# A change to a kernel

A Trainium2 kernel in raw Bass. Each change is traced through the code before it is run; then its result is given, and at the end why.

## The inputs

From the reference program:

~~~python
D_MODEL = 1024
BATCH = 1
SEQ = 256
DEPTH = 1
GRID_W = 64
EPS = 1e-6
GLA_HEADS = 4
GLA_DK = 64
GLA_DV = 128
GLA_RANK = 16
GLA_NORMALIZER = 16.0
GLA_CHUNK = 64
ATT_HEADS = 8
ATT_KV_HEADS = 2
ATT_DH = 64
Q_BLOCK = 128
ROPE_THETA = 10000.0
N_EXPERTS = 32
TOP_K = 4
D_FF = D_MODEL
SWIGLU_ALPHA = 1.702
SWIGLU_LIMIT = 7.0
EXPERT_BLOCK = 256
GLA_QK = GLA_HEADS * GLA_DK
GLA_V = GLA_HEADS * GLA_DV
ATT_Q = ATT_HEADS * ATT_DH
ATT_KV = ATT_KV_HEADS * ATT_DH
D_MIX = GLA_V + ATT_Q
IN_SPLITS = (GLA_QK, GLA_QK, GLA_V, GLA_V, GLA_RANK, GLA_RANK, ATT_Q, ATT_KV, ATT_KV)
D_IN = GLA_QK * 2 + GLA_V * 2 + GLA_RANK * 2 + ATT_Q + ATT_KV * 2
kernel_name = "hybrid_gla_axialgqa_moe_encoder"
_drawn_inputs = setup_inputs
def setup_inputs(seed: int = 0) -> dict:
    key = jax.random.key(seed)
    ks = jax.random.split(key, 20)
    f32 = jnp.float32
    L = DEPTH
    def nrm(k, shape, scale):
        return jax.random.normal(k, shape, f32) * scale
    def gain(k, shape):
        return 1.0 + 0.05 * jax.random.normal(k, shape, f32)
    return {
        "x": nrm(ks[0], (BATCH, SEQ, D_MODEL), 1.0),
        "mix_norm_g": gain(ks[1], (L, D_MODEL)),
        "w_in": nrm(ks[2], (L, D_MODEL, D_IN), D_MODEL ** -0.5),
        "w_gate_f": nrm(ks[3], (L, GLA_RANK, GLA_QK), GLA_RANK ** -0.5),
        "b_gate_f": nrm(ks[4], (L, GLA_QK), 0.1),
        "w_gate_b": nrm(ks[5], (L, GLA_RANK, GLA_QK), GLA_RANK ** -0.5),
        "b_gate_b": nrm(ks[6], (L, GLA_QK), 0.1),
        "gla_head_g": gain(ks[7], (L, GLA_DV)),
        "q_norm_g": gain(ks[8], (L, ATT_DH)),
        "k_norm_g": gain(ks[9], (L, ATT_DH)),
        "w_out": nrm(ks[10], (L, D_MIX, D_MODEL), D_MIX ** -0.5),
        "ffn_norm_g": gain(ks[11], (L, D_MODEL)),
        "w_router": nrm(ks[12], (L, D_MODEL, N_EXPERTS), D_MODEL ** -0.5),
        "b_router": nrm(ks[13], (L, N_EXPERTS), 0.01),
        "w1": nrm(ks[14], (L, N_EXPERTS, D_MODEL, 2 * D_FF), D_MODEL ** -0.5),
        "b1": nrm(ks[15], (L, N_EXPERTS, 2 * D_FF), 0.02),
        "w2": nrm(ks[16], (L, N_EXPERTS, D_FF, D_MODEL), D_FF ** -0.5),
        "b2": nrm(ks[17], (L, N_EXPERTS, D_MODEL), 0.02),
        "final_norm_g": gain(ks[18], (D_MODEL,)),
    }
def setup_inputs(seed=0):
    import zlib
    import numpy as np
    out = dict(_drawn_inputs(seed))
    spreads = {}
    factors = {'q_norm_g': 4.03, 'k_norm_g': 3.393, 'b1': 5.42, 'b2': 6.244}
    for name, (base, spread) in spreads.items():
        noise = np.random.default_rng([zlib.crc32(name.encode()), seed]).standard_normal(out[name].shape)
        drawn = base * np.exp(spread * noise) if base else spread * noise
        out[name] = __import__('jax').numpy.asarray(drawn.astype(out[name].dtype))
    for name, factor in factors.items():
        out[name] = (out[name] * factor).astype(out[name].dtype)
    return out
~~~

## The kernel

This version passes the check below. Parts that the changes do not touch are left out, as marked.

~~~python
from contextlib import ExitStack
import numpy as np
import concourse.bass as bass
from concourse import mybir
F32 = mybir.dt.float32
I32 = mybir.dt.int32
U32 = mybir.dt.uint32
BF16 = mybir.dt.bfloat16
ALU = mybir.AluOpType
ACT = mybir.ActivationFunctionType
AX = mybir.AxisListType
P = 128
SEQ = 256
TILES = SEQ // P
D = 1024
KD = D // P
EPS = 1e-6
GRID_W = 64
GLA_HEADS, DK, DV, RANK, CHUNK = 4, 64, 128, 16, 64
GLA_NORMALIZER = 16.0
CHUNKS = SEQ // CHUNK
HEADS, KV_HEADS, DH = 8, 2, 64
ROPE_THETA = 10000.0
EXPERTS, TOP_K, FF = 32, 4, 1024
PARTS = 3
ALPHA, LIMIT = 1.702, 7.0
# ... lines 27 to 36 left out
CAP = 64
GROUPS = P // CAP
ROUNDS = SEQ // CAP
FG = FF // GROUPS
SUB = FG // P
SLOTS = 8
SLOT = 4096
B_ROWS = PARTS * EXPERTS
CONSTS = 4
LATE = 2
SENTINEL = 3e38
WORK = 14080
# ... lines 49 to 56 stand in the diff
W2_CHUNKS = FF // (W2_ROWS * P)
PER_EXPERT = W1_CHUNKS + W2_CHUNKS
# ... lines 59 to 71 stand in the diff
    p = np.arange(P)
    ident = np.eye(P)
    slots = np.tile(np.arange(1, CAP + 1), (P, GROUPS))
# ... lines 75 to 78 left out
    before = as_bf16_pairs(p[:, None] < p[None, :])
# ... lines 80 to 93 left out
def encoder_layer(nc, x, w_in, w_out, w_router, w1, b1, w2, b2, gate_w, columns, rows, final_g,
                  c_keep, c_front, later, split, out):
    ctx = ExitStack()
    with ctx:
        def sb(name, shape, dt=F32):
            return ctx.enter_context(nc.sbuf_tensor(name, shape, dt))[tuple(slice(None) for _ in shape)]
        def sem(name):
            return ctx.enter_context(nc.semaphore(name))
        ring = sb("ring", [P, SLOTS * SLOT])
# ... lines 103 to 105 left out
        ident, slots = ckeep[:, 0:P], ckeep[:, P:2 * P]
# ... lines 107 to 109 left out
        biases = sb("biases", [P, D])
# ... lines 111 to 114 left out
        gated = wr_sb.rearrange("p k e -> p (k e)").rearrange("p (t c) -> p t c", c=P)
# ... lines 116 to 120 left out
        work = sb("work", [P, WORK])
        class Carve:
            def __init__(self, base, start=0):
                self.base, self.at = base, start
            def __call__(self, *shape):
                n = int(np.prod(shape))
                piece = self.base[:, self.at:self.at + n]
                self.at += n
                if len(shape) == 2:
                    piece = piece.rearrange("p (a b) -> p a b", b=shape[1])
                elif len(shape) == 3:
                    piece = piece.rearrange("p (a b c) -> p a b c", b=shape[1], c=shape[2])
                return piece
# ... lines 134 to 175 left out
        scratch = Carve(ring, 5 * SLOT)
        gA, gM, gB, gX = (scratch(4, SEQ) for _ in range(4))
        decayed = Carve(ring, KD * D_IN)
# ... lines 179 to 185 stand in the diff
        at_split = KD * SEQ + (OUTSIDE - 1) * SLOT
        early_rows = [tok.rearrange("p t d -> p (t d)"), work[:, at_split:at_split + SLOT // W1_ROWS]]
        back = Carve(work)
        chosen = back(TILES * EXPERTS // 2).bitcast(BF16).rearrange("p (t e) -> p t e", e=EXPERTS)
        weight = back(TILES, EXPERTS)
        rank_t = back(TILES, TABLE)
        gate_t = back(TILES, TABLE)
        onehot = back(TILES, CAP)
        gatedT = back(TILES, P)
        xg = back(KD * CAP)
        res = back(D // GROUPS)
        assert back.at <= KD * SEQ
        back = Carve(work, at_split + SLOT // W1_ROWS)
        at_glu = back.at
        glu = back(FG)
        lin = back(FG)
        rows_sb = glu
        part_sb = back(TILES, P)
        gateT = part_sb.rearrange("p t c -> p (t c)")
# ... lines 205 to 215 stand in the diff
            gv_sb gr_sb gr_sig swish_done sg_done qkT_ps qkT_sb
            score_ps nmax_done prob_done prob_normed probT_ps probT_a probT_v attT_ps attT_sb att_used
            backward_ps mix_ps mix_a mix_done ogla_ps ogla_sq ogla_var ogla_rstd ogla_sb
            glaT_ps glaT_v glaT_a h_ps h_done hsq var2 rstd2 hT_ps hT_v hT_a
# ... lines 220 to 232 stand in the diff
        MIX = (2, 5)
# ... lines 234 to 246 stand in the diff
        def row_of(chunk, r, width):
            return chunk[r] if isinstance(chunk, list) else chunk[:, r * width:(r + 1) * width]
        @block.sync
        def _(sp):
            sp.dma_start(h[:, 0, :], x[0:P, :]).then_inc(S.x0_in, 16)
            sp.dma_start(h[:, 1, :], x[P:SEQ, :]).then_inc(S.x1_in, 16)
            for k in range(KD):
                sp.dma_start(w_in_sb[:, k, :], w_in[k * P:(k + 1) * P, :]).then_inc(win_in[k], 16)
# ... lines 255 to 265 left out
            for u in range(W1_RUN):
                for r in range(W1_RUN):
                    sp.dma_start(ffn_pairs[u * P // W1_RUN:(u + 1) * P // W1_RUN, r:KD:W1_RUN],
                                 columns[r:P:W1_RUN, KD + u:2 * KD:W1_RUN],
                                 allow_slow_non_contiguous=True).then_inc(S.pairs_in, 16)
            for kv in range(KV_HEADS):
                sp.dma_start(w_out_att[kv * DH:(kv + 1) * DH, :, :],
                             w_out[GLA_V + kv * 4 * DH:GLA_V + (kv + 1) * 4 * DH, :].rearrange("(b p) n -> p b n", p=DH))\
                    .then_inc(S.w_out_att_in, 16)
            sp.dma_start(w_out_gla, w_out[0:GLA_V, :].rearrange("(k p) n -> p k n", p=P)).then_inc(S.w_out_gla_in, 16)
            def rows_of(e, r):
                if r < W1_CHUNKS:
                    return w1[e].rearrange("(c p r) n -> c p (r n)", p=P, r=W1_RUN)[r // PAIR]
# ... lines 279 to 289 stand in the diff
            def load_early(i):
                load(early[i], early_in[i], EARLY[i] // PER_EXPERT, EARLY[i] % PER_EXPERT)
            def load_split(i):
                e, r = divmod(EARLY[i], PER_EXPERT)
                assert r < W1_CHUNKS
                n = SLOT // W1_ROWS
                for j in range(W1_ROWS):
                    at = r % PAIR * SLOT + j * n
# ... lines 298 to 305 left out
            sp.wait_ge(S.ogla_ps, 1)
            for i in range(OUTSIDE - 1):
                load_early(i)
            sp.wait_ge(S.att_used, 1)
            first_ring(6)
            sp.wait_ge(S.glaT_ps, TILES)
            load_split(OUTSIDE - 1)
            sp.wait_ge(S.h_ps, 2 * TILES)
# ... lines 314 to 348 stand in the diff
                    sp.dma_start(out[0:P, 0:512], tok[:, 0, 0:512]).then_inc(S.stored, 16)
                sp.wait_ge(S.fin_v, t + 1)
                sp.dma_start(out[t * P:(t + 1) * P, 512:D], tok[:, t, 512:D]).then_inc(S.stored, 16)
            sp.wait_ge(S.stored, 16 * 2 * TILES)
        @block.gpsimd
        def _(pool):
# ... lines 355 to 372 left out
            pool.wait_ge(S.const_in, 16 * CONSTS)
            pool.wait_ge(S.swish_done, TILES)
            sg8 = sg.rearrange("p t (h d) -> p (t h) d", d=DV)
            pool.tensor_tensor(sg8, sg8, head_g.rearrange("p (o d) -> p o d", o=1).broadcast_to([P, TILES * GLA_HEADS, DV]),
                               ALU.mult).then_inc(S.sg_done, 1)
            pool.wait_ge(S.ogla_var, 1)
            rsqrt(stat[:, 56:64], stat[:, 48:56], 8).then_inc(S.ogla_rstd, 1)
# ... lines 380 to 385 stand in the diff
        @block.scalar
        def _(act):
            act.dma_start(col, columns).then_inc(S.col_in, 16)
            act.wait_ge(S.x0_in, 16)
            nc.scalar.activation(rot.rearrange("p a b -> p (a b)")[:, 0:D], h[:, 0, :], ACT.Square,
                                 accum_out=stat[:, 0:1]).then_inc(S.sq_done, 1)
            act.wait_ge(S.col_in, 16)
            for k in (2, 3, 6, 7):
                act.wait_ge(S.xT_ps, k // 2 + 1)
                nc.scalar.activation(turned[:, k, :], bank[7][:, (k % 2) * SEQ:(k % 2 + 1) * SEQ], ACT.Copy,
                                     scale=mix_g[:, k:k + 1]).then_inc(S.xT_a, 1)
# ... lines 397 to 399 left out
            def query_out(t):
                nc.scalar.activation(raw[:, t, 0:ATT_Q].rearrange("p (b k d) -> p k b d", k=KV_HEADS, d=DH),
                                     bank[3 + t][:, :].rearrange("p (k b d) -> p k b d", k=KV_HEADS, d=DH), ACT.Copy,
                                     scale=stat[:, 4 + t:5 + t]).then_inc(S.raw_sb, 1)
            act.wait_ge(S.pass1, 2)
            query_out(0)
            for t in range(TILES):
                inv = stat[:, 4 + t:5 + t]
                nc.scalar.activation(raw[:, t, ATT_Q:QK], bank[0][:, t * SEQ:t * SEQ + ATT_KV], ACT.Copy,
                                     scale=inv).then_inc(S.raw_sb, 1)
                nc.scalar.activation(av[:, t, :], bank[0][:, t * SEQ + ATT_KV:(t + 1) * SEQ], ACT.Copy,
                                     scale=inv).then_inc(S.raw_sb, 1)
# ... lines 412 to 505 left out
            act.wait_ge(S.gathered, 1)
            nc.scalar.activation(rows_sb[:, SEQ:2 * SEQ], bank[6][:, 0:SEQ], ACT.Copy).then_inc(S.rows_done, 1)
            def rows_out(n):
# ... lines 509 to 514 stand in the diff
                rows_out(n + 1)
                act.wait_ge(S.hidT_ps, n + 1)
                nc.scalar.activation(hidT, bank[5][:, :].rearrange("p (s q) -> p s q", q=P), ACT.Copy)\
                    .then_inc(S.hidT_sb, 1)
                act.wait_ge(S.gatedT_ps, n + 1)
                nc.scalar.activation(gatedT, bank[7][:, 0:SEQ].rearrange("p (t q) -> p t q", q=P), ACT.Copy)\
# ... lines 521 to 548 stand in the diff
                                     accum_out=stat[:, 8 + i:9 + i]).then_inc(S.ysq, 1)
            act.wait_ge(S.combined, rounds * (TILES * EXPERTS) + (TILES * (EXPERTS - 1) + 1))
            square_y(0)
            square_y(1)
            act.wait_ge(S.combined, rounds * (TILES * EXPERTS) + (TILES * (EXPERTS - 1) + 2))
# ... lines 554 to 562 left out
        def _(dve):
# ... lines 564 to 590 left out
            def part_of(i, n=1):
                rows_ = slice(i * EXPERTS, (i + n) * EXPERTS)
                return nc.vector.tensor_copy(b1_parts[rows_, :], b1_wide[rows_, :])
            def rest_of(i):
                rows_ = slice(i * EXPERTS, (i + 1) * EXPERTS)
# ... lines 596 to 798 left out
            def bias_select(n):
                nc.vector.tensor_scalar(sel, slots[0:B_ROWS, 0:CAP], 0.0, pick[0:B_ROWS, bass.ds(n, 1)], ALU.mult, ALU.add)\
                    .then_inc(S.sel_ready, 1)
# ... lines 802 to 856 left out
            def later_rounds():
# ... lines 858 to 864 left out
                for r in range(1, ROUNDS):
                    last = nc.vector.tensor_scalar(stat[0:1, 12 + r:13 + r], stat[0:1, 12:13], CAP * r + 0.5, None, ALU.is_gt)
                step(last)
                step(nc.vector.tensor_reduce(stat[0:1, 16:17], stat[0:1, 13:12 + ROUNDS], AX.X, ALU.add))
                nc.vector.tensor_copy(extra[0:1, 0:1], stat[0:1, 16:17]).then_inc(S.extra_done, 1)
            def gather_mask(n):
                for t in range(TILES):
# ... lines 872 to 881 stand in the diff
                dve.wait_ge(S.half_gathered, 1)
                nc.vector.tensor_copy(rows_sb[:, 0:SEQ], bank[3][:, 0:SEQ]).then_inc(S.half_rows, 1)
            def half_out(half, b):
                n = KD // 2
                runs = W1_RUN // GROUPS
                dve.wait_ge((S.half_turned, S.turned_ps)[half], 1)
                nc.vector.tensor_tensor(xg[:, half * n * CAP:(half + 1) * n * CAP].rearrange("p (j r c) -> p j r c", j=GROUPS, c=CAP),
# ... lines 889 to 900 stand in the diff
                nc.vector.tensor_scalar(glu, bank[2][:, :], LIMIT, None, ALU.min).then_inc(S.glu_ready, 1)
                nc.vector.tensor_scalar(lin, bank[5][:, :], LIMIT, -LIMIT, ALU.min, ALU.max).then_inc(S.dve_step, 1)
                dve.wait_ge(S.dve_step, n * 2 + (base + 1))
                nc.vector.scalar_tensor_tensor(lin, lin, 1.0, glu, ALU.add, ALU.mult).then_inc(S.dve_step, 1)
# ... lines 905 to 911 stand in the diff
            half_rows_out()
# ... lines 913 to 915 left out
            later_rounds()
# ... lines 917 to 948 stand in the diff
            def mean_y(t):
                nc.vector.tensor_tensor(stat[:, t:t + 1], stat[:, 8 + 2 * t:9 + 2 * t], stat[:, 9 + 2 * t:10 + 2 * t], ALU.add)\
                    .then_inc(S.ysum, 1)
                dve.wait_ge(S.ysum, t + 1)
                mean_eps(stat[:, 2 + t:3 + t], stat[:, t:t + 1], D).then_inc(S.var3, 1)
            def scaled(t):
# ... lines 955 to 961 stand in the diff
            dve.wait_ge(S.ysq, 2)
# ... lines 963 to 970 left out
        def _(pe):
            mm = nc.tensor.matmul
# ... lines 973 to 1223 left out
            def of_group(columns_, g, j):
                n = W2_RUN // GROUPS
                return columns_[:, g * FF:(g + 1) * FF].rearrange("p (m r) -> p m r", r=W2_RUN)[:, :, j * n:(j + 1) * n]
            def start_hidden(n):
                pe.wait_ge(S.sel_ready, n + 1)
                for g in range(2):
                    for j in range(GROUPS):
                        mm(bank[(2, 5)[g]][j * CAP:(j + 1) * CAP, :], sel, of_group(b1_parts, g, j),
                           start=True, stop=False, skip_group_check=True)
# ... lines 1233 to 1258 left out
            def add_row(i):
                t, nb = divmod(i, 2)
# ... lines 1261 to 1265 left out
            RUNS = W1_RUN // GROUPS
# ... lines 1267 to 1275 left out
            def turn_first(half):
                pe.wait_ge((S.half_rows, S.rows_done)[half], 1)
                apart = rows_sb[:, half * RUNS * P:(half + 1) * RUNS * P].rearrange("p (m r) -> p m r", r=RUNS)
# ... lines 1279 to 1281 left out
            def gather(n):
                pe.wait_ge(S.onehot_ready, n + 1)
                pe.wait_ge(S.xg_ready, n)
                if not isinstance(n, int) or n >= 2:
                    pe.wait_ge(S.res_ready, n - 1)
                for t in range(TILES):
                    for j in range(GROUPS):
# ... lines 1289 to 1312 stand in the diff
                    if c in EARLY:
                        i = EARLY.index(c)
                        pe.wait_ge(early_in[i], 16 if i < OUTSIDE - 1 else 16 * W1_ROWS)
                        return early[i] if i < OUTSIDE - 1 else early_rows
                    s = ring_slot(c)
# ... lines 1318 to 1364 stand in the diff
                    start_hidden(n)
                    pe.wait_ge(S.xg_ready, n + 1)
# ... lines 1367 to 1444 stand in the diff
    from concourse.bass_utils import run_bass_kernel_spmd
# ... lines 1446 to 1451 left out
    rows = np.concatenate([np.asarray(v).reshape(-1) for v in (q_norm_g, k_norm_g, gla_head_g, b_router)])
# ... lines 1453 to 1482 left out
~~~

## The check

Each version is built for the chip and then run in the instruction-level simulator with its race detector on. The run must end, and the outputs must be finite and agree with the reference within bounds. A version can fail by a data race, a semaphore race, a deadlock, NaN or inf, wrong values, a read of memory that it has not written, or a refusal by the build. The simulator fills memory that was never written with NaN and refuses most reads of bytes that still belong to an earlier tile.

## Change 1, to the kernel above

~~~diff
--- before.py
+++ after.py
@@ -49,8 +49,7 @@
 EARLY = (19, 31, 49)
 OUTSIDE = len(EARLY)
 TURN = 1
-PAIRS_FROM = 72
-FINE = (3, 4, 5)
+PAIRS_FROM = 50
 W1_ROWS = SLOT // (2 * FF)
 W2_ROWS = SLOT // D
 W1_CHUNKS = KD // W1_ROWS
@@ -59,13 +58,22 @@
 UNROLL = 4
 PER_BODY = UNROLL * PER_EXPERT
 PAIR = 2
-WRITTEN = 4
-BIAS_AT, RESIDUAL_AT = 13, 15
+LAST_TWO = 2
+WRITTEN = 10
+BIAS_AT, RESIDUAL_AT, GAIN_AT = 6, 7, 9
 W1_RUN = PAIR * W1_ROWS
 W2_RUN = PAIR * W2_ROWS
-assert W2_RUN * P == FF and (PAIRS_FROM - OUTSIDE + TURN) % PAIR == 0 and PAIRS_FROM % SLOTS == 0
+assert W2_RUN * P == FF and (PAIRS_FROM - OUTSIDE + TURN) % PAIR == 0
+assert max(EARLY) < PAIRS_FROM <= WRITTEN * PER_EXPERT - SLOTS and PAIRS_FROM % PAIR == 0
+assert BIAS_AT < GAIN_AT < WRITTEN and EARLY[0] < GAIN_AT * PER_EXPERT
 assert PER_BODY % SLOTS == 0 and EXPERTS % UNROLL == 0 and W2_CHUNKS == GROUPS and W2_ROWS == SUB
 LOADS_PER_BODY = PER_BODY // SLOTS
+BODIES = EXPERTS // UNROLL
+HEAD = WRITTEN % UNROLL
+assert (EXPERTS - LAST_TWO - WRITTEN) % UNROLL == 0 and HEAD == LAST_TWO
+LAST_CHUNKS = [(EXPERTS - 2, r) for r in range(W1_CHUNKS)] + [(EXPERTS - 1, r) for r in range(W1_CHUNKS)] \
+    + [(e, W1_CHUNKS + s) for e in (EXPERTS - 2, EXPERTS - 1) for s in range(W2_CHUNKS)]
+FINE_FROM = 2 * W1_CHUNKS
 TABLE = ROUNDS * EXPERTS + UNROLL
 ATT_PAIRS = HEADS // KV_HEADS
 def shape_constants():
@@ -179,7 +187,6 @@
         kk = decayed(4, 7, CHUNK)
         assert decayed.at <= 5 * SLOT
         w_in_sb = ring[:, 0:KD * D_IN].rearrange("p (k n) -> p k n", n=D_IN)
-        fin_g = ring[:, 0:D]
         w_out_att = ring[:, 6 * SLOT:7 * SLOT].rearrange("p (k n) -> p k n", n=D)
         w_out_gla = ring[:, 7 * SLOT:8 * SLOT].rearrange("p (k n) -> p k n", n=D)
         early = [work[:, KD * SEQ + i * SLOT:KD * SEQ + (i + 1) * SLOT] for i in range(OUTSIDE - 1)]
@@ -205,11 +212,21 @@
         hidT = back(SUB, P)
         left = Carve(work, at_split)(TILES, D)
         assert back.at <= WORK
+        end = Carve(work, KD * SEQ)
+        fin_g = end(D)
+        one_row = end(P)[B_ROWS:B_ROWS + 1, :]
+        gain_row = biases[B_ROWS:B_ROWS + 1, :]
+        xg_last = end(KD * CAP)
+        hidT_last = end(SUB, P)
+        gatedT_last = end(TILES, P)
+        res_last = end(D // GROUPS)
+        sig_last = end(FG)
+        assert end.at <= KD * SEQ + SLOT
         b1_wide = tok.rearrange("p t d -> p (t d)")
         hT = [turned[:, :, 0:P], Carve(work, at_glu)(KD, P)]
         ffn_pairs = sb("ffn_pairs", [P, KD])
         bank = [ctx.enter_context(nc.psum_tensor(f"bank{i}", [P, 512], F32))[:, :] for i in range(8)]
-        names = """x0_in x1_in ident_done col_in const_in late_in w_out_att_in w_out_gla_in fin_g_in b1_in b2_in pairs_in stored
+        names = """x0_in x1_in ident_done col_in const_in late_in w_out_att_in w_out_gla_in gain_in b1_in b2_in pairs_in stored
             sq_done var_done rstd_done xT_ps xT_v xT_a diag_done rms_ps rms_sb pass1 pass2 pass3
             zg_tok zgT_ps zg_sb gqk_sb raw_sb raw_sq hvar_done hrstd_done rope_done wr_done
             gates_ps gates_sb gabs gln arg_done exp_done gla_ready kk_done
@@ -220,13 +237,15 @@
             parts_ps part_sb_done logit_ps top_done wexp_done chosen_done rank_ps count_ps tables_done gateT_ps gateT_sb extra_done
             onehot_ready onehot_first half_gathered half_rows half_turned half_xg gathered rows_done turned_ps xg_ready glu_ready sig_ready hid_ready combined
             gated_ready gatedT_ps gatedT_sb hidT_ps hidT_sb res_ready chunk_used
+            one_done gain_ps gain_sb lin_out lin_swished
             y_gained ysq ysum var3 fin_a fin_v
             dve_step pool_step b1_split marks sel_ready""".split()
         S = type("Semaphores", (), {n: sem(n) for n in names})
         win_in = [sem(f"win_in{k}") for k in range(KD)]
         slot_in = [sem(f"slot_in{s}") for s in range(SLOTS)]
         pair_in = [sem(f"pair_in{s}") for s in range(SLOTS // PAIR)]
-        piece_in = [sem(f"piece_in{i}") for i in range(GROUPS * len(FINE))]
+        piece_in = win_in
+        assert len(piece_in) == GROUPS * (len(LAST_CHUNKS) - FINE_FROM)
         early_in = [sem(f"early_in{s}") for s in range(OUTSIDE)]
         Y = (0, 1, 3, 4)
         PAIR_BANKS = ((0, 1), (3, 4))
@@ -234,13 +253,17 @@
         VALUES, BACKWARD = 6, 7
         PARTS_BANK = (6, 0)
         block = ctx.enter_context(nc.Block())
-        ring_chunks = [c for c in range(WRITTEN * PER_BODY) if c not in EARLY]
+        ring_chunks = [c for c in range(WRITTEN * PER_EXPERT) if c not in EARLY]
         def slot_of(c):
             return (c - OUTSIDE + TURN) % SLOTS
         def ring_slot(c):
             return (ring_chunks.index(c) + TURN) % SLOTS
         def slot(s):
             return ring[:, s * SLOT:(s + 1) * SLOT]
+        def singles(s):
+            return (PAIRS_FROM - 1 - OUTSIDE - (s - TURN) % SLOTS) // SLOTS + 1
+        def last_slot(j):
+            return slot_of(HEAD * PER_EXPERT + j)
         def halves(tile, i):
             n = W2_ROWS // GROUPS
             return tile.rearrange("p (m r) -> p m r", r=W2_ROWS)[:, :, i * n:(i + 1) * n]
@@ -279,11 +302,12 @@
                 return w2[e].rearrange("(p r) n -> p (r n)", r=W2_RUN)
             def load(to, loaded, e, r):
                 sp.dma_start(to, rows_of(e, r)[:, r % PAIR * SLOT:(r % PAIR + 1) * SLOT]).then_inc(loaded, 16)
-            def load_pieces(to, e, r):
+            def load_pieces(j, to, e, r):
                 for i in range(GROUPS):
                     n = SLOT // GROUPS
                     at = r % PAIR * SLOT + i * n
-                    sp.dma_start(to[:, i * n:(i + 1) * n], rows_of(e, r)[:, at:at + n]).then_inc(piece_in[FINE.index(r) * GROUPS + i], 16)
+                    sp.dma_start(to[:, i * n:(i + 1) * n], rows_of(e, r)[:, at:at + n])\
+                        .then_inc(piece_in[(j - FINE_FROM) * GROUPS + i], 16)
             def first_ring(s):
                 c = (s - TURN) % SLOTS
                 load(slot(s), slot_in[s], c // PER_EXPERT, c % PER_EXPERT)
@@ -314,35 +338,37 @@
             first_ring(7)
             def load_pair(s, e, r):
                 sp.dma_start(ring[:, s * SLOT:(s + PAIR) * SLOT], rows_of(e, r)).then_inc(pair_in[s // PAIR], 16)
+            bias_used = BIAS_AT * PER_EXPERT + PER_EXPERT
+            gain_sent = False
             for i in range(SLOTS, len(ring_chunks)):
                 c, s = ring_chunks[i], ring_slot(ring_chunks[i])
+                if not gain_sent and ring_chunks[i - SLOTS] + 1 >= bias_used:
+                    sp.wait_ge(S.chunk_used, bias_used)
+                    sp.dma_start(gain_row, final_g).then_inc(S.gain_in, 16)
+                    gain_sent = True
                 if c < PAIRS_FROM:
                     sp.wait_ge(S.chunk_used, ring_chunks[i - SLOTS] + 1)
                     load(slot(s), slot_in[s], c // PER_EXPERT, c % PER_EXPERT)
                 elif c % PAIR == 0:
-                    sp.wait_ge(S.chunk_used, ring_chunks[i - SLOTS] + PAIR)
+                    sp.wait_ge(S.chunk_used, ring_chunks[i - SLOTS + PAIR - 1] + 1)
                     load_pair(s, c // PER_EXPERT, c % PER_EXPERT)
+            assert gain_sent
             sp.wait_ge(S.extra_done, 1)
             rounds = sp.value_load(extra[0:1, 0:1], min_val=0, max_val=ROUNDS - 1)
-            bodies = EXPERTS // UNROLL
-            last = rounds * bodies + (bodies - 1)
-            with sp.Fori(WRITTEN, last) as it:
-                for u in range(0, PER_BODY, PAIR):
+            last = rounds * BODIES + (BODIES - 1)
+            with sp.Fori(WRITTEN // UNROLL, last) as it:
+                for u in range(HEAD * PER_EXPERT, HEAD * PER_EXPERT + PER_BODY, PAIR):
                     q, r = divmod(u, PER_EXPERT)
                     s = slot_of(u)
                     sp.wait_ge(S.chunk_used, it * PER_BODY + (u - SLOTS + PAIR))
                     load_pair(s, (it * UNROLL + q) % EXPERTS, r)
-            for u in range(PER_BODY):
-                q, r = divmod(u, PER_EXPERT)
-                sp.wait_ge(S.chunk_used, last * PER_BODY + (u - SLOTS + 1))
-                if q == UNROLL - 1 and r in FINE:
-                    load_pieces(slot(slot_of(u)), EXPERTS - 1, r)
+            for j, (e, r) in enumerate(LAST_CHUNKS):
+                s = last_slot(j)
+                sp.wait_ge(S.chunk_used, last * PER_BODY + (HEAD * PER_EXPERT + j - SLOTS + 1))
+                if j < FINE_FROM:
+                    load(slot(s), slot_in[s], e, r)
                 else:
-                    load(slot(slot_of(u)), slot_in[slot_of(u)], EXPERTS - UNROLL + q, r)
-            final_first = (EXPERTS - 1) * PER_EXPERT
-            assert slot_of(final_first) == 0
-            sp.wait_ge(S.chunk_used, last * PER_BODY + (final_first % PER_BODY + 1))
-            sp.dma_start(fin_g, final_g.broadcast_to([P, D])).then_inc(S.fin_g_in, 16)
+                    load_pieces(j, slot(s), e, r)
             for t in range(TILES):
                 if t == 0:
                     sp.wait_ge(S.fin_a, 1)
@@ -380,6 +406,8 @@
             for t in range(TILES):
                 pool.wait_ge(S.var2, t + 1)
                 rsqrt(stat[:, 4 + t:5 + t], stat[:, 2 + t:3 + t], 1).then_inc(S.rstd2, 1)
+            pool.wait_ge(S.chunk_used, EARLY[0] + 1)
+            pool.memset(one_row, 1.0).then_inc(S.one_done, 1)
             for t in range(TILES):
                 pool.wait_ge(S.var3, t + 1)
                 rsqrt(stat[:, 4 + t:5 + t], stat[:, 2 + t:3 + t], 1).then_inc(S.rstd2, 1)
@@ -509,6 +537,10 @@
                 act.wait_ge(S.gathered, n + 1)
                 act.wait_ge(S.hid_ready, n)
                 nc.scalar.activation(rows_sb, bank[6][:, :], ACT.Copy).then_inc(S.rows_done, 1)
+            def spread_gain():
+                for nb in range(2):
+                    act.wait_ge(S.gain_ps, nb + 1)
+                    nc.scalar.activation(fin_g[:, nb * 512:(nb + 1) * 512], bank[7][:, :], ACT.Copy).then_inc(S.gain_sb, 1)
             def expert(n):
                 act.wait_ge(S.glu_ready, n + 1)
                 nc.scalar.activation(bank[2][:, :], glu, ACT.Sigmoid, scale=ALPHA).then_inc(S.sig_ready, 1)
@@ -521,28 +553,39 @@
                     .then_inc(S.gatedT_sb, 1)
                 act.wait_ge(S.chunk_used, (n + 1) * PER_EXPERT)
                 nc.scalar.activation(res, bank[6][:, :], ACT.Copy).then_inc(S.res_ready, 1)
-            for n in range(UNROLL):
+            for n in range(WRITTEN):
+                if n == GAIN_AT:
+                    spread_gain()
                 expert(n)
-            bodies = EXPERTS // UNROLL
             act.wait_ge(S.extra_done, 1)
             rounds = act.value_load(extra[0:1, 0:1], min_val=0, max_val=ROUNDS - 1)
-            with act.Fori(1, rounds * bodies + (bodies - 1)) as it:
-                for q in range(UNROLL):
+            with act.Fori(WRITTEN // UNROLL, rounds * BODIES + (BODIES - 1)) as it:
+                for q in range(HEAD, HEAD + UNROLL):
                     expert(it * UNROLL + q)
-            final = rounds * EXPERTS + (EXPERTS - 1)
-            for q in range(UNROLL - 1):
-                expert(rounds * EXPERTS + (EXPERTS - UNROLL + q))
-            for i in range(GROUPS):
-                act.wait_ge(S.glu_ready, final + (i + 1))
-                nc.scalar.activation(halves(bank[2][:, :], i), halves(glu, i), ACT.Sigmoid, scale=ALPHA).then_inc(S.sig_ready, 1)
-                act.wait_ge(S.hidT_ps, final + (i + 1))
-                nc.scalar.activation(hidT[:, 2 * i:2 * i + 2, :], bank[(6, 2)[i]][:, 0:SEQ].rearrange("p (r q) -> p r q", q=P), ACT.Copy)\
-                    .then_inc(S.hidT_sb, 1)
-            act.wait_ge(S.gatedT_ps, final + 1)
-            nc.scalar.activation(gatedT, bank[7][:, 0:SEQ].rearrange("p (t q) -> p t q", q=P), ACT.Copy)\
-                .then_inc(S.gatedT_sb, 1)
-            act.wait_ge(S.chunk_used, (final + 1) * PER_EXPERT)
+            n = rounds * EXPERTS + (EXPERTS - 2)
+            def swish(n):
+                act.wait_ge(S.glu_ready, n + 1)
+                nc.scalar.activation(sig_last, glu, ACT.Sigmoid, scale=ALPHA).then_inc(S.sig_ready, 1)
+            def gates_out(n, to):
+                act.wait_ge(S.gatedT_ps, n + 1)
+                nc.scalar.activation(to, bank[7][:, 0:SEQ].rearrange("p (t q) -> p t q", q=P), ACT.Copy).then_inc(S.gatedT_sb, 1)
+            def hidden_out(n, to, b):
+                act.wait_ge(S.hidT_ps, n + 1)
+                nc.scalar.activation(to, bank[b][:, :].rearrange("p (s q) -> p s q", q=P), ACT.Copy).then_inc(S.hidT_sb, 1)
+            act.wait_ge(S.gathered, n + 2)
+            act.wait_ge(S.hid_ready, n)
+            nc.scalar.activation(rows_sb, bank[6][:, :], ACT.Copy).then_inc(S.rows_done, 1)
+            gates_out(n, gatedT_last)
+            swish(n)
+            hidden_out(n, hidT, 7)
+            act.wait_ge(S.hid_ready, n + 1)
+            swish(n + 1)
+            gates_out(n + 1, gatedT)
+            hidden_out(n + 1, hidT_last, 5)
+            act.wait_ge(S.chunk_used, n * PER_EXPERT + (FINE_FROM + W2_CHUNKS))
             nc.scalar.activation(res, bank[6][:, :], ACT.Copy).then_inc(S.res_ready, 1)
+            act.wait_ge(S.chunk_used, n * PER_EXPERT + len(LAST_CHUNKS))
+            nc.scalar.activation(res_last[:, 0:256], bank[2][:, 0:256], ACT.Copy).then_inc(S.res_ready, 1)
             def square_y(i):
                 t, nb = divmod(i, 2)
                 nc.scalar.activation(left[:, t, nb * 512:(nb + 1) * 512], bank[Y[i]][:, :], ACT.Square,
@@ -872,10 +915,10 @@
                     last = nc.vector.tensor_scalar(onehot[:, t, :], slots[:, 0:CAP], rank_t[:, t, bass.ds(n, 1)],
                                                    stat[:, 4 + t:5 + t], ALU.is_equal, ALU.mult)
                 last.then_inc(S.onehot_ready, 1)
-            def gathered_out(n):
+            def gathered_out(n, to, b):
                 dve.wait_ge(S.turned_ps, n + 1)
-                nc.vector.tensor_tensor(xg.rearrange("p (h r c) -> p h r c", h=GROUPS, c=CAP),
-                                        bank[2][:, :].rearrange("p (r h c) -> p h r c", h=GROUPS, c=CAP),
+                nc.vector.tensor_tensor(to.rearrange("p (h r c) -> p h r c", h=GROUPS, c=CAP),
+                                        bank[b][:, :].rearrange("p (r h c) -> p h r c", h=GROUPS, c=CAP),
                                         ffn_pairs.rearrange("p (h r o) -> p h r o", h=GROUPS, o=1).broadcast_to([P, GROUPS, W1_RUN, CAP]),
                                         ALU.mult).then_inc(S.xg_ready, 1)
             def half_rows_out():
@@ -889,12 +932,14 @@
                                         bank[b][:, SEQ:2 * SEQ].rearrange("p (r j c) -> p j r c", j=GROUPS, c=CAP),
                                         ffn_pairs[:, half * n:(half + 1) * n].rearrange("p (j r o) -> p j r o", j=GROUPS, o=1)
                                         .broadcast_to([P, GROUPS, runs, CAP]), ALU.mult).then_inc((S.half_xg, S.xg_ready)[half], 1)
-            def expert(n):
+            def gated_out(n):
                 dve.wait_ge(S.gatedT_ps, n)
                 for t in range(TILES):
                     last = nc.vector.tensor_scalar(gated[:, t, :], slots, rank_t[:, t, bass.ds(n, 1)],
                                                    gate_t[:, t, bass.ds(n, 1)], ALU.is_equal, ALU.mult)
                 last.then_inc(S.gated_ready, 1)
+            def expert(n):
+                gated_out(n)
                 dve.wait_ge(S.gathered, n + 1)
                 gather_mask(n + 1)
                 dve.wait_ge(S.chunk_used, n * PER_EXPERT + W1_CHUNKS)
@@ -905,7 +950,7 @@
                 dve.wait_ge(S.dve_step, n * 2 + (base + 2))
                 dve.wait_ge(S.sig_ready, n + 1)
                 nc.vector.tensor_tensor(lin, lin, bank[2][:, :], ALU.mult).then_inc(S.hid_ready, 1)
-                gathered_out(n + 1)
+                gathered_out(n + 1, xg, 2)
                 bias_select(n + 1)
             first_mask(0)
             first_mask(1)
@@ -917,32 +962,34 @@
             dve.wait_ge(S.gateT_ps, 1)
             nc.vector.tensor_copy(gateT[B_ROWS:P, :], bank[7][B_ROWS:P, 0:SEQ]).then_inc(S.gateT_sb, 1)
             base = steps[0]
-            for n in range(UNROLL):
+            for n in range(WRITTEN):
                 expert(n)
-            bodies = EXPERTS // UNROLL
             dve.wait_ge(S.extra_done, 1)
             rounds = dve.value_load(extra[0:1, 0:1], min_val=0, max_val=ROUNDS - 1)
-            with dve.Fori(1, rounds * bodies + (bodies - 1)) as it:
-                for q in range(UNROLL):
+            with dve.Fori(WRITTEN // UNROLL, rounds * BODIES + (BODIES - 1)) as it:
+                for q in range(HEAD, HEAD + UNROLL):
                     expert(it * UNROLL + q)
-            final = rounds * EXPERTS + (EXPERTS - 1)
-            for q in range(UNROLL - 1):
-                expert(rounds * EXPERTS + (EXPERTS - UNROLL + q))
-            dve.wait_ge(S.gatedT_ps, final)
-            for t in range(TILES):
-                last = nc.vector.tensor_scalar(gated[:, t, :], slots, rank_t[:, t, bass.ds(final, 1)],
-                                               gate_t[:, t, bass.ds(final, 1)], ALU.is_equal, ALU.mult)
-            last.then_inc(S.gated_ready, 1)
-            dve.wait_ge(S.chunk_used, final * PER_EXPERT + W1_CHUNKS)
-            for i in range(GROUPS):
-                lin_i = halves(lin, i)
-                nc.vector.tensor_scalar(halves(glu, i), halves(bank[2][:, :], i), LIMIT, None, ALU.min).then_inc(S.glu_ready, 1)
-                nc.vector.tensor_scalar(lin_i, halves(bank[5][:, :], i), LIMIT, -LIMIT, ALU.min, ALU.max).then_inc(S.dve_step, 1)
-                dve.wait_ge(S.dve_step, final * 2 + (base + 2 * i + 1))
-                nc.vector.scalar_tensor_tensor(lin_i, lin_i, 1.0, halves(glu, i), ALU.add, ALU.mult).then_inc(S.dve_step, 1)
-                dve.wait_ge(S.dve_step, final * 2 + (base + 2 * i + 2))
-                dve.wait_ge(S.sig_ready, final + (i + 1))
-                nc.vector.tensor_tensor(lin_i, lin_i, halves(bank[2][:, :], i), ALU.mult).then_inc(S.hid_ready, 1)
+            n = rounds * EXPERTS + (EXPERTS - 2)
+            def swiglu(n, turn, w1_done):
+                dve.wait_ge(S.chunk_used, w1_done)
+                nc.vector.tensor_scalar(glu, bank[2][:, :], LIMIT, None, ALU.min).then_inc(S.glu_ready, 1)
+                nc.vector.tensor_scalar(lin, bank[5][:, :], LIMIT, -LIMIT, ALU.min, ALU.max).then_inc(S.lin_out, 1)
+                dve.wait_ge(S.lin_out, turn)
+                nc.vector.scalar_tensor_tensor(lin, lin, 1.0, glu, ALU.add, ALU.mult).then_inc(S.lin_swished, 1)
+                dve.wait_ge(S.lin_swished, turn)
+                dve.wait_ge(S.sig_ready, n + 1)
+                nc.vector.tensor_tensor(lin, lin, sig_last, ALU.mult).then_inc(S.hid_ready, 1)
+            gated_out(n)
+            dve.wait_ge(S.gathered, n + 1)
+            gather_mask(n + 1)
+            gated_out(n + 1)
+            gathered_out(n + 1, xg_last, 7)
+            bias_select(n + 1)
+            swiglu(n, 1, n * PER_EXPERT + W1_CHUNKS)
+            dve.wait_ge(S.hidT_ps, n + 1)
+            swiglu(n + 1, 2, n * PER_EXPERT + FINE_FROM)
+            dve.wait_ge(S.chunk_used, n * PER_EXPERT + len(LAST_CHUNKS))
+            nc.vector.tensor_copy(res_last[:, 256:512], bank[2][:, 256:512]).then_inc(S.res_ready, 1)
             def gained(t, nb):
                 cols = slice(nb * 512, (nb + 1) * 512)
                 nc.vector.tensor_tensor(tok[:, t, cols], bank[Y[2 * t + nb]][:, :], fin_g[:, cols], ALU.mult).then_inc(S.y_gained, 1)
@@ -955,7 +1002,7 @@
                 dve.wait_ge(S.rstd2, TILES + t + 1)
                 nc.vector.scalar_tensor_tensor(tok[:, t, 512:D], bank[Y[2 * t + 1]][:, :], stat[:, 4 + t:5 + t], fin_g[:, 512:D],
                                                ALU.mult, ALU.mult).then_inc(S.fin_v, 1)
-            dve.wait_ge(S.fin_g_in, 16)
+            dve.wait_ge(S.gain_sb, 2)
             dve.wait_ge(S.combined, rounds * (TILES * EXPERTS) + (TILES * (EXPERTS - 1) + 1))
             dve.wait_ge(S.ysq, 1)
             gained(0, 0)
@@ -1289,24 +1336,32 @@
                         last = mm(bank[6][j * CAP:(j + 1) * CAP, :], onehot[:, t, :], h[:, t, j * 512:(j + 1) * 512],
                                   start=t == 0, stop=t == TILES - 1, skip_group_check=True)
                 last.then_inc(S.gathered, 1)
-            def turn_rows(n):
+            def turn_rows(n, b):
                 pe.wait_ge(S.rows_done, n + 1)
                 apart = rows_sb.rearrange("p (m r) -> p m r", r=W1_RUN)
                 for r in range(W1_RUN):
-                    last = nc.tensor.transpose(bank[2][:, r * P:(r + 1) * P], apart[:, :, r], ident)
+                    last = nc.tensor.transpose(bank[b][:, r * P:(r + 1) * P], apart[:, :, r], ident)
                 last.then_inc(S.turned_ps, 1)
+            def spread_gain(c):
+                if c % 2 == 0:
+                    pe.wait_ge(S.gatedT_sb, GAIN_AT)
+                    pe.wait_ge(S.one_done, 1)
+                    pe.wait_ge(S.gain_in, 16)
+                    if c > 0:
+                        pe.wait_ge(S.gain_sb, c // 2)
+                    mm(bank[7][:, :], one_row, gain_row[:, c * 256:(c + 2) * 256], start=True, stop=True).then_inc(S.gain_ps, 1)
             def add_h(i):
                 t, nb = divmod(i, 2)
                 mm(bank[Y[i]][:, :], ident, h[:, t, nb * 512:(nb + 1) * 512], start=False, stop=False, skip_group_check=True)
-            def combine(i, start=False, stop=False):
+            def combine(i, start=False, stop=False, columns_=gatedT, rows_=res):
                 t, j = divmod(i, 2)
-                last = mm(bank[Y[i]][:, :], gatedT[j * CAP:(j + 1) * CAP, t, :], res[j * CAP:(j + 1) * CAP, :],
+                last = mm(bank[Y[i]][:, :], columns_[j * CAP:(j + 1) * CAP, t, :], rows_[j * CAP:(j + 1) * CAP, :],
                           start=start, stop=stop, skip_group_check=True)
                 if j == 1:
                     last.then_inc(S.combined, 1)
-            def nth_in_body(u):
-                return u // SLOTS + 1
-            def loaded(q, r, it, final_body):
+            def nth_pair(u):
+                return (u - PAIRS_FROM) // SLOTS + 1
+            def loaded(q, r, it):
                 u = q * PER_EXPERT + r
                 if isinstance(it, int):
                     c = it * PER_BODY + u
@@ -1318,47 +1373,40 @@
                     if c < PAIRS_FROM:
                         pe.wait_ge(slot_in[s], (ring_chunks.index(c) // SLOTS + 1) * 16)
                     elif r % PAIR == 0:
-                        pe.wait_ge(pair_in[s // PAIR], ((c - PAIRS_FROM) // SLOTS + 1) * 16)
+                        pe.wait_ge(pair_in[s // PAIR], nth_pair(c) * 16)
                     return slot(s)
                 s = slot_of(u)
-                if final_body:
-                    singles = (PAIRS_FROM - 1 - OUTSIDE - (s - TURN) % SLOTS) // SLOTS + 1
-                    pe.wait_ge(slot_in[s], (singles + nth_in_body(u)) * 16)
-                elif r % PAIR == 0:
-                    pe.wait_ge(pair_in[s // PAIR], (it * LOADS_PER_BODY + (nth_in_body(u) - PAIRS_FROM // SLOTS)) * 16)
+                if r % PAIR == 0:
+                    pe.wait_ge(pair_in[s // PAIR], (it * LOADS_PER_BODY + nth_pair(u)) * 16)
                 return slot(s)
-            def slot_for(q, r):
-                return slot(slot_of(q * PER_EXPERT + r))
-            def last_hidden(n, q):
-                def turn(i):
-                    pe.wait_ge(S.hid_ready, n + (i + 1))
-                    apart = lin.rearrange("p (m r) -> p m r", r=W2_ROWS)
-                    for r in range(2):
-                        last = nc.tensor.transpose(bank[(6, 2)[i]][:, r * P:(r + 1) * P], apart[:, :, 2 * i + r], ident)
-                    last.then_inc(S.hidT_ps, 1)
-                def second_layer(s, r):
-                    chunk = slot_for(q, W1_CHUNKS + s)
+            def first_layer(chunk, c, x):
+                for r in range(W1_ROWS):
+                    k = c * W1_ROWS + r
                     for j in range(GROUPS):
-                        last = mm(bank[6][j * CAP:(j + 1) * CAP, :], hidT[:, r, s * CAP:(s + 1) * CAP],
+                        for g in range(2):
+                            last = mm(bank[(2, 5)[g]][j * CAP:(j + 1) * CAP, :], x[:, k * CAP:(k + 1) * CAP],
+                                      of_group(row_of(chunk, r, 2 * FF), g, j), start=False, stop=k == KD - 1,
+                                      skip_group_check=True)
+                return last
+            def second_layer(chunk, s, rows_, b, hidden):
+                for r in rows_:
+                    for j in range(GROUPS):
+                        last = mm(bank[b][j * CAP:(j + 1) * CAP, :], hidden[:, r, s * CAP:(s + 1) * CAP],
                                   row_of(chunk, r, D)[:, j * 512:(j + 1) * 512], start=s == 0 and r == 0,
                                   stop=s == W2_CHUNKS - 1 and r == W2_ROWS - 1, skip_group_check=True)
-                    return last
+                return last
+            def turn_hidden(n, b):
+                pe.wait_ge(S.hid_ready, n + 1)
+                apart = lin.rearrange("p (m r) -> p m r", r=W2_ROWS)
+                for r in range(W2_ROWS):
+                    last = nc.tensor.transpose(bank[b][:, r * P:(r + 1) * P], apart[:, :, r], ident)
+                last.then_inc(S.hidT_ps, 1)
+            def turn_gated(n):
                 pe.wait_ge(S.gated_ready, n + 1)
-                pe.wait_ge(S.gatedT_sb, n)
                 for t in range(TILES):
                     last = nc.tensor.transpose(bank[7][:, t * P:(t + 1) * P], gated[:, t, :], ident)
                 last.then_inc(S.gatedT_ps, 1)
-                turn(0)
-                for s in range(W2_CHUNKS):
-                    for r in range(W2_ROWS):
-                        if r % 2 == 0:
-                            pe.wait_ge(piece_in[FINE.index(W1_CHUNKS + s) * GROUPS + r // 2], 16)
-                            pe.wait_ge(S.hidT_sb, n + (1 if s == 0 and r == 0 else 2))
-                        if s == 0 and r == 1:
-                            turn(1)
-                        last = second_layer(s, r)
-                    last.then_inc(S.chunk_used, 1)
-            def expert(n, q, it, first=False, second=False, rows=None, final=False, final_body=False):
+            def expert(n, q, it, first=False, second=False, rows=None):
                 if first:
                     pe.wait_ge(S.half_xg, 1)
                 else:
@@ -1367,78 +1415,97 @@
                 for c in range(W1_CHUNKS):
                     if first and c == W1_CHUNKS // 2:
                         pe.wait_ge(S.xg_ready, 1)
-                    fine = final and c in FINE
-                    chunk = slot_for(q, c) if fine else loaded(q, c, it, final_body)
-                    for r in range(W1_ROWS):
-                        k = c * W1_ROWS + r
-                        if fine:
-                            pe.wait_ge(piece_in[FINE.index(c) * GROUPS + r], 16)
-                        for j in range(GROUPS):
-                            for g in range(2):
-                                last = mm(bank[(2, 5)[g]][j * CAP:(j + 1) * CAP, :], xg[:, k * CAP:(k + 1) * CAP],
-                                          of_group(row_of(chunk, r, 2 * FF), g, j), start=False, stop=k == KD - 1,
-                                          skip_group_check=True)
-                    last.then_inc(S.chunk_used, 1)
+                    first_layer(loaded(q, c, it), c, xg).then_inc(S.chunk_used, 1)
                     if first and c == 0:
                         turn_first(1)
                     if first and c == 1:
                         turn_gates()
                     if rows:
                         rows(c)
-                if not final:
-                    gather(n + 1)
+                gather(n + 1)
                 if not first:
                     pe.wait_ge(S.res_ready, n)
                     if second:
                         pe.wait_ge(S.extra_done, 1)
                     for i in range(4):
                         combine(i, start=second)
-                if final:
-                    last_hidden(n, q)
-                    return
-                pe.wait_ge(S.hid_ready, n + 1)
-                apart = lin.rearrange("p (m r) -> p m r", r=W2_ROWS)
-                for r in range(W2_ROWS):
-                    last = nc.tensor.transpose(bank[5][:, r * P:(r + 1) * P], apart[:, :, r], ident)
-                last.then_inc(S.hidT_ps, 1)
-                pe.wait_ge(S.gated_ready, n + 1)
+                turn_hidden(n, 5)
                 if first:
                     pe.wait_ge(S.gateT_sb, 1)
                 else:
                     pe.wait_ge(S.gatedT_sb, n)
-                for t in range(TILES):
-                    last = nc.tensor.transpose(bank[7][:, t * P:(t + 1) * P], gated[:, t, :], ident)
-                last.then_inc(S.gatedT_ps, 1)
-                turn_rows(n + 1)
+                if rows == spread_gain:
+                    pe.wait_ge(S.gain_sb, 2)
+                turn_gated(n)
+                turn_rows(n + 1, 2)
                 pe.wait_ge(S.hidT_sb, n + 1)
                 for s in range(W2_CHUNKS):
-                    chunk = loaded(q, W1_CHUNKS + s, it, final_body)
-                    for r in range(W2_ROWS):
-                        for j in range(GROUPS):
-                            last = mm(bank[6][j * CAP:(j + 1) * CAP, :], hidT[:, r, s * CAP:(s + 1) * CAP],
-                                      row_of(chunk, r, D)[:, j * 512:(j + 1) * 512], start=s == 0 and r == 0,
-                                      stop=s == W2_CHUNKS - 1 and r == W2_ROWS - 1, skip_group_check=True)
-                    last.then_inc(S.chunk_used, 1)
+                    second_layer(loaded(q, W1_CHUNKS + s, it), s, range(W2_ROWS), 6, hidT).then_inc(S.chunk_used, 1)
+            def last_two(n):
+                def one_chunk(j, x):
+                    s = last_slot(j)
+                    pe.wait_ge(slot_in[s], (singles(s) + 1) * 16)
+                    first_layer(slot(s), j % W1_CHUNKS, x).then_inc(S.chunk_used, 1)
+                def one_piece(j, i, b, hidden):
+                    pe.wait_ge(piece_in[(j - FINE_FROM) * GROUPS + i], 32)
+                    rows_ = range(i * W2_ROWS // GROUPS, (i + 1) * W2_ROWS // GROUPS)
+                    last = second_layer(slot(last_slot(j)), j % W2_CHUNKS, rows_, b, hidden)
+                    if i == GROUPS - 1:
+                        last.then_inc(S.chunk_used, 1)
+                start_hidden(n)
+                pe.wait_ge(S.xg_ready, n + 1)
+                one_chunk(0, xg)
+                gather(n + 1)
+                one_chunk(1, xg)
+                pe.wait_ge(S.gatedT_sb, n)
+                turn_gated(n)
+                one_chunk(2, xg)
+                pe.wait_ge(S.gatedT_sb, n + 1)
+                turn_rows(n + 1, 7)
+                one_chunk(3, xg)
+                pe.wait_ge(S.res_ready, n)
+                for i in range(4):
+                    combine(i)
+                pe.wait_ge(S.lin_out, 1)
+                start_hidden(n + 1)
+                pe.wait_ge(S.xg_ready, n + 2)
+                one_chunk(4, xg_last)
+                turn_hidden(n, 7)
+                for j in range(5, FINE_FROM):
+                    one_chunk(j, xg_last)
+                pe.wait_ge(S.hidT_sb, n + 1)
+                one_piece(8, 0, 6, hidT)
+                one_piece(8, 1, 6, hidT)
+                turn_gated(n + 1)
+                one_piece(9, 0, 6, hidT)
+                turn_hidden(n + 1, 5)
+                one_piece(9, 1, 6, hidT)
+                pe.wait_ge(S.hidT_sb, n + 2)
+                one_piece(10, 0, 2, hidT_last)
+                pe.wait_ge(S.res_ready, n + 1)
+                for i in range(4):
+                    combine(i, columns_=gatedT_last)
+                one_piece(10, 1, 2, hidT_last)
+                one_piece(11, 0, 2, hidT_last)
+                one_piece(11, 1, 2, hidT_last)
+                pe.wait_ge(S.gatedT_sb, n + 2)
+                pe.wait_ge(S.res_ready, n + 3)
+                for i in range(4):
+                    combine(i, stop=True, rows_=res_last)
             first_gather(0, 0)
             first_gather(0, 1)
             first_gather(1, 0)
             turn_first(0)
             first_gather(1, 1)
-            for n in range(WRITTEN * UNROLL):
+            for n in range(WRITTEN):
                 expert(n, n % UNROLL, n // UNROLL, first=n == 0, second=n == 1,
-                       rows=add_row if n == BIAS_AT else add_h if n == RESIDUAL_AT else None)
-            bodies = EXPERTS // UNROLL
+                       rows={BIAS_AT: add_row, RESIDUAL_AT: add_h, GAIN_AT: spread_gain}.get(n))
             pe.wait_ge(S.extra_done, 1)
             rounds = pe.value_load(extra[0:1, 0:1], min_val=0, max_val=ROUNDS - 1)
-            with pe.Fori(WRITTEN, rounds * bodies + (bodies - 1)) as it:
-                for q in range(UNROLL):
+            with pe.Fori(WRITTEN // UNROLL, rounds * BODIES + (BODIES - 1)) as it:
+                for q in range(HEAD, HEAD + UNROLL):
                     expert(it * UNROLL + q, q, it)
-            for q in range(UNROLL):
-                expert(rounds * EXPERTS + (EXPERTS - UNROLL + q), q, rounds * bodies + (bodies - 1),
-                       final=q == UNROLL - 1, final_body=True)
-            pe.wait_ge(S.res_ready, rounds * EXPERTS + EXPERTS)
-            for i in range(4):
-                combine(i, stop=True)
+            last_two(rounds * EXPERTS + (EXPERTS - 2))
 def kernel(x, mix_norm_g, w_in, w_gate_f, b_gate_f, w_gate_b, b_gate_b, gla_head_g, q_norm_g, k_norm_g,
            w_out, ffn_norm_g, w_router, b_router, w1, b1, w2, b2, final_norm_g):
     import concourse.bacc as bacc
~~~

### Trace

1. The hunks in order.
 - Constants: `PAIRS_FROM` 72→50, `FINE` dropped, `WRITTEN` 4 (bodies) →10 (experts), `GAIN_AT = 9`, `LAST_CHUNKS`, `FINE_FROM = 8`.
 - Buffers: `fin_g` leaves `ring` for `work` at KD*SEQ; `one_row`, `gain_row` (a row of `biases`), `xg_last`, `hidT_last`, `gatedT_last`, `res_last`, `sig_last` are new.
 - Semaphores: `gain_in one_done gain_ps gain_sb lin_out lin_swished` are new; `piece_in = win_in`.
 - sync: pair waits, gain load, tail of 12 chunks. gpsimd: memset of `one_row`.
 - scalar, vector, tensor: ten static experts, a loop over `HEAD..HEAD+4`, a joint tail for two experts; `spread_gain` through bank 7.

2. Asserts. W1_ROWS = 4096/2048 = 2, W2_ROWS = 4, W1_CHUNKS = 4, W2_CHUNKS = 1024/512 = 2, PER_EXPERT = 6, PER_BODY = 24. (50-3+1) = 48 is even. 49 < 50 <= 60-8 = 52 holds. EARLY[0] = 19 < 54 holds. (32-2-10) % 4 = 0 and HEAD = 2 = LAST_TWO. `piece_in` needs 2*(12-8) = 8 = KD. All hold. W1_RUN = 4, W2_RUN = 8, 8*128 = 1024 = FF.

3. Carve `end` from KD*SEQ = 2048: 1024+128+512+512+256+512+512 = 3456 <= 4096. This is `early[0]`, holding chunk 19. B_ROWS = 96, so `one_row` is partition 96, `gain_row` partition 96 of `biases`, both 32-aligned. `gatedT` and `res` are in `back`, below 2048, so no overlap. `early[1]` starts at 6144, untouched.

4. Who reads `early[0]` last? Chunk 19 in expert 3. `pool.wait_ge(S.chunk_used, EARLY[0] + 1)` gives 20, after that chunk's last matmul. `fin_g` is written after `gain_ps` in expert 9; the other carves come in the tail. No later writer of `early[0]` is printed. Closed.

5. Is `biases` row 96 free when the gain lands? `bias_used` = 6*6+6 = 42. `add_row` runs in expert 6 (chunks 36..41), between W1 chunks, so 42 used covers its matmuls. Whether `add_row` reads more of `biases` is left out, but it finishes there, and `b2` rows are added once by it. `gain_row` is [1, D]; `final_g` must be [1, D], as the removed `final_g.broadcast_to([P, D])` needed. Is 42 reached without needing later loads? `ring_chunks[i-8]+1 >= 42` is the first i whose predecessor chunk is at least 41, so the next load would wait at least that much anyway. Predecessors go to chunk 51 for chunk 59, so `gain_sent` becomes true. No deadlock.

6. Ring slots. ring_chunks index of c >= 50 is c-3; slot (c-2)%8 for both functions. For c = 50, i = 47, predecessor index 39: chunk 41 (indexes 39 → c with two early below, 19 and 31, so 41). The pair wait takes ring_chunks[40]+1 = 43. For c = 56: i = 53, predecessor index 45 → chunk 47 ; index 46 → 48 ; wait 49. Slots (54%8, 7) = 6,7; chunk 48's slot: index 46 → 47%8 = 7. Right. For c = 58: slots 0,1; predecessors indexes 47, 48 → chunks 50, 51; wait 52. Right.

7. Singles per slot: chunks below 50 in the ring number 47 (50 less three early). `singles(s)` = (46-(s-1)%8)//8+1. For s = 1: 6; s = 7: 46-6 = 40 → 6; s = 0: 46-7 = 39 → 5. 47 = 7*6+5. Agrees.

8. Pairs: `nth_pair(50)` = 1, 58 → 2. Loop it = 2: u = 12..34, global 60..82. u = 12, c = 60: slot 58%8 = 2, prior pair on slots 2,3 was chunk 52, first; wait is it*3 + (12-50)//8+1 = 6 + (-5) + 1 = 2. Right. c = 58: slot 0, u = 58-48 = 10, static. c = 66: slot 0, u = 18: 6 + (-32//8 = -4)+1 = 3? Chunk 50 slot 48%8 = 0, first; 58 slot 0, second; 66 third. Right. Sync waits it*24+u-6 = 54 for c = 60, covering chunks 52, 53. Right.

9. Loop range: it 2..6 with rounds = 0: global 60..179, experts 10..29. Tail n = 30, chunks 180..191. Sync tail wait: last*24+12+j-7 with last = 7: 168+12-7 = 173 for j = 0, that is chunk 172 used, slot 170%8 = 2; j = 0 slot (12-2)%8 = 2. Right. With r=1 rounds, expert mod 32 takes (it*4+q)%32 for q up to 5: wraps properly.

10. Tail order on `chunk_used`: single increments in order j = 0..11; chunk 10's second piece comes after `combine`. j = 8 load waits chunk j = 0 used. Pieces: `win_in[k]` had 16 from the first load; then 32 each once. Index (j-8)*2+i, eight distinct. The first 16 were consumed by the input projection long before. Fine. slot_in waits (singles+1)*16, j = 0..7 in eight distinct slots. Good.

11. PE, bank by bank. `start_hidden(n)` writes banks 2, 5: bank 2 was read for xg of n and the hidT copy of bank 5; `xg_ready n+1` follows only afterwards, yet the previous `expert` begins the same with `sel_ready`, whose increment comes after `gathered_out` in DVE order, and `hidT_sb` was waited on by PE. Closed. `gather(n+1)` into bank 6: `res_ready` n-1 is waited; expert n-1's res is copied after chunk_used, bank 6... with `gather(n)` printed waiting `res_ready, n - 1` for argument n, argument n+1 gives n, so res of n-1 is out. Good.

12. `turn_gated(n)` writes bank 7: waits `gatedT_sb, n`. `turn_rows(n+1, 7)` waits `gatedT_sb, n+1`. The ACT tail: rows copy needs `gathered n+2` and `hid_ready n`; then gates_out. DVE: `gated_out(n)`, `gather_mask`, `gated_out(n+1)` waits `gatedT_ps n+1`, so `gated` is free; `gathered_out` reads bank 7, after `turned_ps n+2`. `turn_hidden(n,7)` follows `xg_ready n+2`. PE stalls in order: `lin_out 1` needs swiglu(n): `chunk_used` n*6+4, met by chunk 3. DVE reaches it after `turned_ps`, before chunk 3. `turn_rows` needs `rows_done n+2`, from ACT first. No cycle.

13. `start_hidden(n+1)` waits `lin_out 1`: glu and lin reads of banks 2 and 5 precede it, DVE being FIFO, and `lin_out` attached to the second. Bank 2's sigmoid now goes to `sig_last`. `sel_ready` n+2 from `bias_select(n+1)`, one per expert; the previous `sel` reader was `start_hidden(n)`, before `gather`, hence covered by `turned_ps`. Closed.

14. `xg` versus `xg_last`: separate. `lin` rewritten by swiglu(n+1) after `hidT_ps n+1`. `glu` aliases `rows_sb`: rows copied in ACT after `hid_ready n`; DVE writes glu after `turned_ps n+2`. `sig_last` rewritten by swish(n+1) after `hid_ready n+1`. Good.

15. `hidden_out(n, hidT, 7)`: `hidT_ps n+1`. Then `turn_gated(n+1)` overwrites bank 7 after PE waited `hidT_sb n+1`. Good. `turn_hidden(n+1,5)`: bank 5 read by lin before `hid_ready n+2`. ACT: gates_out(n+1) needs `gatedT_ps n+2`, issued after chunk 8, before the hidT of n+1. `gatedT` overwritten by gates_out(n+1) while combine of expert n-1 used it: that combine precedes `turn_gated(n+1)`. Good. one_piece(8,0) into bank 6: rows of n+1 read from bank 6, covered by `rows_done`.

16. Bank 2 for n+1: written at j = 10 after `hid_ready n+2` via turn_hidden. `res` in ACT waits `chunk_used` n*6+10, bank 6; `res` was last read by the n-1 combine, done before. `res_ready n+1` met. Then ACT and DVE both read bank 2: ACT `bank[2][:, 0:256]`, DVE `bank[2][:, 256:512]`, both triggered by the same `chunk_used` n*6+12.

17. Does anything order those two reads? ACT has only its own `chunk_used` wait; DVE likewise; neither waits on the other's `res_ready`. The Trainium skill's PSUM page states that ScalarE and VectorE reads of one bank and quadrant at once raise `PSUM_COLLISION`, disjoint columns and reads against reads included. Partitions are all 128 in both, bank 2 in both.

18. Is it met on the schedule? Both wait for the same last event. ACT has `res` copied earlier, at chunk 10; DVE finished swiglu. Both start together. The two `res_ready` increments reach n+3 commutatively, so no semaphore race there.

19. `spread_gain` in expert 9: bank 7 matmul waits `gatedT_sb 9`, ACT runs before expert(9), `gain_sb 2` precedes turn_gated. `gain_row` at partition 96 and `one_row` at 96 share the row group. K = 1 float32, fine. DVE later waits `gain_sb 2`. Closed.

20. Weighing: every count, alias and wait traced closes, and values would be right. What remains is the unordered pair of reads of bank 2 by two engines at the tail, certain on every schedule to be unordered. The forecast is a PSUM bank conflict reported as a data race, with the reservation that a checker may not count two reads.

Verdict before the run: it fails with a data race (chance of passing: 36 in 100).

### Result

The version failed with a data race.

~~~text
PsumBankConflict: PSUM bank conflict (core 0): Activation READ(bank2) and the earlier DVE READ(bank2) both use PSUM bank 2, partitions 0-31, and nothing orders them: the earlier instruction is DVE instruction #505 and engine Activation is only synchronized with DVE instructions through #504.
Prior Instruction I-1668 : DVE TensorCopy wait:S[chunk_used]>=R[DVE_tmp_1665] out=[dt.float32@work_set+4736:[[14080, 128], [1, 256]]] in=[dt.float32@bank2_set+256:[[512, 128], [1, 256]]]  update:S[res_ready]++1
Current Instruction I-791 : ACT Activation wait:S[chunk_used]>=R[Activation_tmp_788] out=[dt.float32@work_set+4480:[[14080, 128], [1, 256]]] in=[dt.float32@bank2_set:[[512, 128], [1, 256]], 0, 1, 0] func=ActivationFunctionType.Copy  update:S[res_ready]++1
~~~

## Trying a fix

Steps 16 and 17 found it: Activation I-791 and DVE I-1668 read columns 0:256 and 256:512 of bank 2 on one `chunk_used` count, sharing partitions 0-31. A repair that keeps both engines copying from bank 2 needs an order or disjoint quadrants; splitting at partition `CAP` supplies the latter.

~~~diff
--- before.py
+++ after.py
@@ -586,5 +586,5 @@
             nc.scalar.activation(res, bank[6][:, :], ACT.Copy).then_inc(S.res_ready, 1)
             act.wait_ge(S.chunk_used, n * PER_EXPERT + len(LAST_CHUNKS))
-            nc.scalar.activation(res_last[:, 0:256], bank[2][:, 0:256], ACT.Copy).then_inc(S.res_ready, 1)
+            nc.scalar.activation(res_last[0:CAP, :], bank[2][0:CAP, :], ACT.Copy).then_inc(S.res_ready, 1)
             def square_y(i):
                 t, nb = divmod(i, 2)
@@ -990,5 +990,5 @@
             swiglu(n + 1, 2, n * PER_EXPERT + FINE_FROM)
             dve.wait_ge(S.chunk_used, n * PER_EXPERT + len(LAST_CHUNKS))
-            nc.vector.tensor_copy(res_last[:, 256:512], bank[2][:, 256:512]).then_inc(S.res_ready, 1)
+            nc.vector.tensor_copy(res_last[CAP:P, :], bank[2][CAP:P, :]).then_inc(S.res_ready, 1)
             def gained(t, nb):
                 cols = slice(nb * 512, (nb + 1) * 512)
~~~

Activation now reads partitions 0-63 of bank 2 and DVE partitions 64-127, so they share no quadrant. Together they still fill all of `res_last`, and `res_ready` still reaches `n + 3` before the last `combine` calls. No count or space changes. The risks are a checker that keys this conflict by whole bank, which the named partitions 0-31 speak against, and a second fault later in the tail. Chance of passing: 87 in 100.

The patched version passed the check.

The run confirms that a split at partition 64 leaves no conflict in the check, and it showed no further fault in the tail; the patched version was not run on a chip. The patch cures the fault and adds no order. It gives up the split by columns: each engine now reads 512 columns on half the partitions. A `dve.wait_ge(S.res_ready, n + 2)` before the VectorE copy would also mend it, by putting that copy after the ScalarE copy.

## Why change 1 failed

The rule stands in the message and in the Trainium skill's page on PSUM: two engines on one bank and quadrant at once collide, reads against reads and disjoint columns included, while different quadrants of one bank may be read together. Before the change the last result went through bank 6, and ScalarE alone copied it whole into `res`, so no second reader had to be ordered.

On a chip the same skill page reports error 1004 and wrong data for overlapping reads. One event releases both, so harm is likely; not run.

The trace in hindsight. The forecast was right. Steps 16 to 18 decided it, and they hold. Recounted: `res_last` starts at 2048+1024+128+512+512+256 = 4480, as the message prints; the tail's first sync wait is 168+12-7 = 173; singles are 7*6+5 = 47. Step 18's claim that the two `res_ready` increments cause no semaphore race fits the code: PE's `n + 1` wait comes before the chunk that releases the VectorE copy. Step 20's reservation, that a checker may not count two reads, is settled: it does. Steps 5 and 10 lean on left-out lines, the body of `add_row` and the first waits on `win_in`. The run of the patched version raised nothing on them.

To carry over. When a change splits the evacuation of one PSUM bank between ScalarE and VectorE, check that something separates the two reads: disjoint columns do not; another bank, another quadrant or a wait for the other engine's read does.
